# A change to a kernel

A Trainium2 kernel in Tile. Each change is traced through the code before it is run; then its result is given, and at the end why.

## The inputs

From the reference program:

~~~python
D_MODEL = 1024
BATCH = 1
SEQ = 1024
DEPTH = 1
HEAD_DIM = 64
NA_HEADS = 8
NA_WIDTH = NA_HEADS * HEAD_DIM
NA_KH = 8
NA_KW = 16
GRID_W = 64
SWA_Q_HEADS = 8
SWA_KV_HEADS = 2
SWA_WIDTH = SWA_Q_HEADS * HEAD_DIM
SWA_KV_WIDTH = SWA_KV_HEADS * HEAD_DIM
SWA_WINDOW = 128
SWA_BLOCK = 128
ROPE_THETA = 10000.0
MIX_WIDTH = NA_WIDTH + SWA_WIDTH
LN_EPS = 1e-5
MASK_VALUE = -1e30
SECTION_WIDTHS = (NA_WIDTH, NA_WIDTH, NA_WIDTH, NA_WIDTH, SWA_WIDTH, SWA_KV_WIDTH, SWA_KV_WIDTH, SWA_WIDTH)
IN_WIDTH = sum(SECTION_WIDTHS)
SPLIT_POINTS = tuple(sum(SECTION_WIDTHS[:i + 1]) for i in range(len(SECTION_WIDTHS) - 1))
DEEPNORM_ALPHA = (2.0 * DEPTH) ** 0.25
DEEPNORM_BETA = (8.0 * DEPTH) ** -0.25
kernel_name = "hymba_natten_swa_deepnorm_encoder"
_drawn_inputs = setup_inputs
def setup_inputs(seed: int = 0) -> dict:
    key = jax.random.key(seed)
    k_x, k_in, k_rpb, k_sink, k_out, k_g, k_b = jax.random.split(key, 7)
    x = jax.random.normal(k_x, (BATCH, SEQ, D_MODEL), jnp.float32)
    col_scale = jnp.concatenate([
        jnp.ones((2 * NA_WIDTH,), jnp.float32),
        jnp.full((NA_WIDTH,), DEEPNORM_BETA, jnp.float32),
        jnp.ones((NA_WIDTH + SWA_WIDTH + SWA_KV_WIDTH,), jnp.float32),
        jnp.full((SWA_KV_WIDTH,), DEEPNORM_BETA, jnp.float32),
        jnp.ones((SWA_WIDTH,), jnp.float32),
    ])
    w_in = jax.random.normal(k_in, (DEPTH, D_MODEL, IN_WIDTH), jnp.float32) * (D_MODEL ** -0.5) * col_scale
    rel_pos_bias = 0.02 * jax.random.normal(k_rpb, (DEPTH, NA_HEADS, 2 * NA_KH - 1, 2 * NA_KW - 1), jnp.float32)
    sink_logits = 0.5 * jax.random.normal(k_sink, (DEPTH, SWA_Q_HEADS), jnp.float32)
    w_out = jax.random.normal(k_out, (DEPTH, MIX_WIDTH, D_MODEL), jnp.float32) * (MIX_WIDTH ** -0.5) * DEEPNORM_BETA
    ln_gain = 1.0 + 0.02 * jax.random.normal(k_g, (DEPTH, D_MODEL), jnp.float32)
    ln_bias = 0.02 * jax.random.normal(k_b, (DEPTH, D_MODEL), jnp.float32)
    return {"x": x, "w_in": w_in, "rel_pos_bias": rel_pos_bias, "sink_logits": sink_logits,
            "w_out": w_out, "ln_gain": ln_gain, "ln_bias": ln_bias}
def setup_inputs(seed=0):
    import zlib
    import numpy as np
    out = dict(_drawn_inputs(seed))
    spreads = {}
    factors = {'rel_pos_bias': 64.0, 'sink_logits': 64.0, 'ln_gain': 7.316, 'ln_bias': 7.415}
    for name, (base, spread) in spreads.items():
        noise = np.random.default_rng([zlib.crc32(name.encode()), seed]).standard_normal(out[name].shape)
        drawn = base * np.exp(spread * noise) if base else spread * noise
        out[name] = __import__('jax').numpy.asarray(drawn.astype(out[name].dtype))
    for name, factor in factors.items():
        out[name] = (out[name] * factor).astype(out[name].dtype)
    return out
~~~

## The kernel

This version passes the check below.

~~~python
from contextlib import ExitStack
import concourse.bass as bass
import concourse.tile as tile
from concourse import mybir
from concourse.masks import make_identity
F32 = mybir.dt.float32
F32R = mybir.dt.float32r
F16 = mybir.dt.float16
I32 = mybir.dt.int32
AF = mybir.ActivationFunctionType
ALU = mybir.AluOpType
S = 1024
D = 1024
HD = 64
GW = 64
ROWS = 16
KT = D // 128
ALPHA = 2.0 ** 0.25
EPS = 1e-5
NEG = -1e30
PSCALE = 2.0 ** 14
LTT, LPP, BP, BH, BR, ND, NA, NX, F1 = 1, 5, 2, 7, 3, 1, 1, 4, 0.2
NSPLIT, NP = 4, 2
ORDER = ["zb0", "z0", "zb1", "kb", "qb0", "z1", "qb1", "zb2", "qb2", "k0", "qb3", "zb3", "q0", "k1", "q1",
         "k2", "q2", "z2", "k3", "q3", "z3"]
NPRO = 6
FILL = ORDER[NPRO:]
FILL_AT = [0, 8, 17, 25, 33, 41, 49, 57, 66, 74, 81, 89, 97, 105, 112, 120, 123, 126, 128, 131, 134]
ZTAG = {"z3": "zv", "zb3": "zc", "z2": "zs"}
X1AT = 4
VA_AT = [50, 53, 56, 59]
WO_TAG = ("wr", "wr", "wr", "wh", "wl", "wh", "wl", "wh", "wl")
M_AT = [105, 112, 115]
WO_LD = [111, 112, 113, 121, 122, 123, 129, 130, 131]
WIN0 = (0, 8, 24, 40)
WINW = (24, 32, 32, 24)
NKEY = tuple(12 * w for w in WINW)
BOFF = (0, NKEY[0], NKEY[0], NKEY[0] + NKEY[1])
BTOT = 2 * (NKEY[0] + NKEY[1] + NKEY[3])
ROPE_PERM = list(range(0, 16)) + list(range(32, 48)) + list(range(16, 32)) + list(range(48, 64))
SWAP = list(range(16, 32)) + list(range(0, 16))
def hybrid_block(ctx, tc, xT, x, wt, wv, wo, bias, sink, gain, lbias, cos, sin, bmask, out):
    nc = tc.nc
    PS = bass.MemoryType.PSUM
    const = ctx.enter_context(tc.tile_pool(name="const", bufs=1))
    big = ctx.enter_context(tc.tile_pool(name="big", bufs=32))
    wp = ctx.enter_context(tc.tile_pool(name="wp", bufs=3))
    zp = ctx.enter_context(tc.tile_pool(name="zp", bufs=1))
    dram = ctx.enter_context(tc.tile_pool(name="dram", bufs=1, space=bass.MemoryType.DRAM))
    ps2 = ctx.enter_context(tc.tile_pool(name="ps2", bufs=2, space=PS))
    ps1 = ctx.enter_context(tc.tile_pool(name="ps1", bufs=1, space=PS))
    def bank(tag):
        bufs = {"pj": 2, "s": 3, "t": 2, "ot": 1}[tag]
        return (ps1 if bufs == 1 else ps2).tile([128, 512], F32, tag=tag, name=f"ps_{tag}", bufs=bufs)
    vd = dram.tile([4, S, 256], F16, name="vd")
    vwin = [dram.tile([4, ROWS, WINW[b] * 256], F16, name=f"vwin{b}") for b in range(4)]
    def half_tile(name):
        return big.tile([128, 512], F32R, tag="big", name=name)
    xh, xl = {}, {}
    for half in range(2):
        for k in range(KT):
            xh[half, k] = half_tile(f"xh{half}{k}")
            xl[half, k] = half_tile(f"xl{half}{k}")
    zt = {}
    def zslot(name, tag="z"):
        return zp.tile([128, S], F32, tag=tag, name=name, bufs=5 if tag == "z" else 1)
    identf = const.tile([128, 128], F32, name="identf")
    make_identity(nc, identf)
    vb = zp.tile([128, 8, 2, 2, HD], F16, tag="zv", name="vb", bufs=1)
    vsc = const.tile([128, 6], F32, name="vsc")
    vsch = const.tile([128, 6], F32, name="vsch")
    bm = const.tile([128, 384], F32, name="bm")
    sk = const.tile([128, 8], F32, name="sk")
    nsk = const.tile([128, 8], F32, name="nsk")
    raws, parts, tiles = {}, {}, {}
    def stk(kind):
        if kind == "q":
            return tiles["kq"].tile([128, S], F32R, tag="qs", name="qs", bufs=4)
        return tiles["kq"].tile([128, S], F32R, tag="ks", name="ks", bufs=8)
    ENG = ("act", "dve", "pool", "sp")
    queues = {e: [] for e in ENG}
    clock = {"step": None}
    class Op:
        def __init__(self, eng, fn, deps, prio):
            self.eng, self.fn, self.deps, self.step = eng, fn, [d for d in deps if d is not None], None
            self.prio, self.born, self.lag = prio, clock["step"], 2 if eng == "sp" else 0
        def emit(self):
            self.fn()
            self.step = -1 if clock["step"] is None else clock["step"]
    def enq(eng, fn, *deps, prio=1):
        op = Op(eng, fn, deps, prio)
        if clock["step"] is None:
            op.emit()
        else:
            queues[eng].append(op)
        return op
    def pop(eng, n):
        q = queues[eng]
        ready = [op for op in q if all(d.step is not None and d.step + d.lag < clock["step"] for d in op.deps)]
        for op in sorted(ready, key=lambda op: op.prio)[:n]:
            q.remove(op)
            op.emit()
    def need(*ops):
        for op in ops:
            if op.step is None:
                need(*op.deps)
                queues[op.eng].remove(op)
                op.emit()
    NH = 2 * len(ORDER)
    def w_load(m):
        if m < NH:
            raw = wp.tile([128, 4, 128], F32, tag="wr", name=f"wr{m}", bufs=3)
            nc.sync.dma_start(raw, wt[m // 2, m % 2])
            raws[m] = raw
    def w_split(m):
        if m >= NH:
            return
        def hi():
            h = wp.tile([128, 4, 128], F32R, tag="wh", name=f"wh{m}")
            l = wp.tile([128, 4, 128], F32R, tag="wl", name=f"wl{m}")
            parts[m] = (h, l)
            nc.scalar.copy(h, raws[m])
        def lo():
            h, l = parts[m]
            nc.gpsimd.tensor_sub(l, raws.pop(m), h.bitcast(F32))
        o = enq("act", hi, load_ops.get(("w", m)))
        o = enq("pool", lo, o)
        w_ops[m] = o
        load_ops["w", m + 3] = enq("sp", lambda: w_load(m + 3), o)
    w_ops, stk_ops, load_ops = {}, {}, {}
    stks = {}
    def split_q(p, half, src, dep=None):
        sl = slice(512 * half, 512 * half + 512)
        grid = not isinstance(p, str)
        ops = []
        def aps(j):
            if ("q", p, j) not in stks:
                stks["q", p, j] = stk("q")
            t = stks["q", p, j]
            a, o = slice(64 * j, 64 * j + 64), slice(64 - 64 * j, 128 - 64 * j)
            if grid:
                hi, lo = (t[r, sl].rearrange("p (b r c) -> p r b c", b=4, r=8) for r in (a, o))
                return hi, lo, src[a].rearrange("p (r b c) -> p r b c", b=4, r=8)
            return t[a, sl], t[o, sl], src[a]
        def hi(j):
            h, l, v = aps(j)
            nc.scalar.copy(h, v)
        def lo(j):
            h, l, v = aps(j)
            nc.vector.tensor_sub(l, v, h.bitcast(F32))
        prio = 0 if dep is None else 1
        for j in range(2):
            o = enq("act", lambda j=j: hi(j), dep, prio=prio)
            ops.append(enq("dve", lambda j=j: lo(j), o, prio=prio))
        stk_ops.setdefault(p, []).extend(ops)
        return ops
    def split_k(p, half, src, dep=None):
        sl = slice(512 * half, 512 * half + 512)
        ops, dup = [], []
        def aps(j):
            if ("kh", p, j) not in stks:
                stks["kh", p, j] = stk("kh")
                stks["kl", p, j] = stk("kl")
            return (stks["kh", p, j], stks["kl", p, j],
                    slice(64 * j, 64 * j + 64), slice(64 - 64 * j, 128 - 64 * j))
        def hi(j):
            h, l, a, o = aps(j)
            nc.scalar.activation(h[a, sl], src[a], AF.Copy, scale=0.125)
        def lo(j):
            h, l, a, o = aps(j)
            nc.vector.scalar_tensor_tensor(l[a, sl], src[a], 0.125, h[a, sl].bitcast(F32),
                                           op0=ALU.mult, op1=ALU.subtract)
        def dup_(j, w):
            h, l, a, o = aps(j)
            t = (h, l)[w]
            nc.gpsimd.tensor_copy(t[o, sl], t[a, sl])
        prio = 0 if dep is None else 1
        for j in range(2):
            o1 = enq("act", lambda j=j: hi(j), dep, prio=prio)
            o2 = enq("dve", lambda j=j: lo(j), o1, prio=prio)
            ops.append(o2)
            dup.append(enq("pool", lambda j=j: dup_(j, 0), o1))
            dup.append(enq("pool", lambda j=j: dup_(j, 1), o2))
        stk_ops.setdefault(p, []).extend(dup)
        return ops
    def rope(ps, half):
        live = clock["step"] is not None
        sl = slice(512 * half, 512 * half + 512)
        eng, mul = ("pool", nc.gpsimd) if live else ("dve", nc.vector)
        raw = tiles["ap"].tile([128, 512], F32, tag="va", name="rp_raw", bufs=5)
        sw = tiles["ap"].tile([128, 512], F32, tag="va", name="rp_sw", bufs=5)
        o1 = enq("act", lambda: nc.scalar.copy(raw, ps), prio=0)
        o2 = enq("dve", lambda: nc.vector.stream_shuffle(sw, raw, SWAP), o1)
        o3 = enq(eng, lambda: mul.tensor_mul(raw, raw, tiles["cos"][:, sl]), o2)
        o4 = enq(eng, lambda: mul.tensor_mul(sw, sw, tiles["sin"][:, sl]), o2)
        o5 = enq(eng, lambda: mul.tensor_add(raw, raw, sw), o3, o4)
        return raw, o1, o5
    def evac(name, half, ps):
        sl = slice(512 * half, 512 * half + 512)
        kind = name.rstrip("0123")
        p = int(name[-1]) if name[-1].isdigit() else 0
        if kind in ("kb", "qb"):
            raw, o1, o5 = rope(ps, half)
            if kind == "kb":
                split_k("b", half, raw, o5)
            else:
                split_q(f"b{p}", half, raw, o5)
            return [o1]
        if kind == "k":
            return split_k(p, half, ps)
        if kind == "q":
            return split_q(p, half, ps)
        e = 4 + p if kind == "zb" else p
        if half == 0:
            zt[e] = zslot(f"z{e}", ZTAG.get(name, "z"))
        if name in ORDER[:3]:
            nc.scalar.activation(zt[e][:, sl], ps, AF.Silu)
            return []
        o = enq("act", lambda: nc.scalar.activation(zt[e][:, sl], ps, AF.Tanh, scale=0.5), prio=0)
        o2 = enq("dve", lambda: nc.vector.scalar_tensor_tensor(
            zt[e][:, sl], zt[e][:, sl], 1.0, ps, op0=ALU.add, op1=ALU.mult), o, prio=0)
        stk_ops.setdefault(name, []).append(o2)
        return [o2]
    def z_col(e):
        c = e if e < 4 else 4 + (e - 4) // 2
        return (vsc if e in (4, 0, 5) else vsch)[:, c:c + 1]
    groups = []
    def new_group():
        if len(groups) >= 2:
            need(*groups[-2])
        return bank("pj")
    def project(name):
        n = ORDER.index(name)
        w_split(2 * n + 2)
        for half in range(2):
            ps = new_group()
            for k in range(KT):
                if k % 4 == 0:
                    need(w_ops[2 * n + k // 4])
                h, l = parts[2 * n + k // 4]
                if half == 1 and k == 4:
                    w_split(2 * n + 3)
                for i, (a, b) in enumerate(((h, xh), (h, xl), (l, xh))):
                    nc.tensor.matmul(ps, a[:, k % 4, :], b[half, k],
                                     start=(k == 0 and i == 0), stop=(k == KT - 1 and i == 2))
                    if not (k == KT - 1 and i == 2):
                        yield
            groups.append(evac(name, half, ps))
            yield
    fill = []
    def pump_all(names):
        fill.extend(project(n) for n in names)
        pump(10 ** 6)
    def pump(n):
        while n > 0 and fill:
            try:
                next(fill[0])
                n -= 1
            except StopIteration:
                fill.pop(0)
    with ExitStack() as vctx:
        vp = vctx.enter_context(tc.tile_pool(name="vp", bufs=2))
        vw = vctx.enter_context(tc.tile_pool(name="vw", bufs=1))
        wvh, wvl = [], []
        warm = vp.tile([128, 512], F16, name="warm", bufs=1)
        nc.vector.memset(warm, 0.0)
        ps = bank("ot")
        for _ in range(6):
            nc.tensor.matmul(ps, warm[:, :128], warm, start=True, stop=True)
        def load_x(half, k, cuts=(0, 512)):
            raw = vp.tile([128, 512], F32, tag="xr", name="xraw", bufs=4)
            for a, b in zip(cuts, cuts[1:]):
                nc.sync.dma_start(raw[:, a:b], xT[half, k, :, a:b])
                yield
            for a, b in zip(cuts, cuts[1:]):
                (nc.scalar.copy if len(cuts) == 2 else nc.vector.tensor_copy)(xh[half, k][:, a:b], raw[:, a:b])
                yield
            for a, b in zip(cuts, cuts[1:]):
                nc.vector.tensor_sub(xl[half, k][:, a:b], raw[:, a:b], xh[half, k][:, a:b].bitcast(F32))
                yield
        def load_wv(k, cuts=(0, 640)):
            raw = vp.tile([128, 640], F32, tag="wvr", name="wvraw", bufs=3)
            for a, b in zip(cuts, cuts[1:]):
                nc.sync.dma_start(raw[:, a:b], wv[k, :, a:b])
                yield
            h = vw.tile([128, 640], F32R, name=f"wvh{k}")
            l = vw.tile([128, 640], F32R, name=f"wvl{k}")
            wvh.append(h)
            wvl.append(l)
            for a, b in zip(cuts, cuts[1:]):
                nc.scalar.copy(h[:, a:b], raw[:, a:b])
                yield
            for a, b in zip(cuts, cuts[1:]):
                nc.vector.tensor_sub(l[:, a:b], raw[:, a:b], h[:, a:b].bitcast(F32))
                yield
        def interleave(*gens):
            gens = list(gens)
            while gens:
                gens = [g for g in gens if next(g, g) is not g]
        def v_mms(ps, t, a, k, passes=(0, 1, 2)):
            ts = slice(128 * (t % 4), 128 * (t % 4) + 128)
            cs = slice(320 * a, 320 * a + 320)
            for i in passes:
                lh, rh = ((xh, wvh), (xl, wvh), (xh, wvl))[i]
                nc.tensor.matmul(ps[:, :320], lh[t // 4, k][:, ts], rh[k][:, cs],
                                 start=(k == 0 and i == 0), stop=(k == KT - 1 and i == 2))
        v32 = [vw.tile([128, 640], F32, name=f"v32_{t}") for t in range(8)]
        vmax = vw.tile([128, 640], F32, name="vmax")
        nc.vector.memset(vmax, 0.0)
        def v_out(ps, t, a):
            cs = slice(320 * a, 320 * a + 320)
            nc.scalar.copy(v32[t][:, cs], ps[:, :320])
            nc.vector.scalar_tensor_tensor(vmax[:, cs], v32[t][:, cs], -1.0, vmax[:, cs], op0=ALU.mult, op1=ALU.max)
            nc.vector.tensor_max(vmax[:, cs], vmax[:, cs], v32[t][:, cs])
        tags = ("pj", "pj", "s", "s", "t", "t", "s", "ot")
        banks = [bank(t) for t in tags]
        with tc.manual_schedule():
            first = load_wv(0, (0, 320, 640)), load_x(0, 0, (0, 256, 512))
            for i in (0, 1, 1):
                next(first[i])
            interleave(*first)
            interleave(load_wv(1), load_x(0, 1))
            for k in range(KT):
                if k + 2 < KT:
                    interleave(load_wv(k + 2), load_x(0, k + 2))
                if k >= X1AT:
                    interleave(load_x(1, 2 * (k - X1AT)))
                    interleave(load_x(1, 2 * (k - X1AT) + 1))
                for ps in ([0], [1], [2]) if k == 0 else ([0, 1, 2],):
                    for a in range(2):
                        for t in range(4):
                            v_mms(banks[2 * t + a], t, a, k, ps)
            for m in range(3):
                w_load(m)
            w_split(0)
            w_split(1)
            for nm, src, tag in (("cos", cos, "zc"), ("sin", sin, "zs")):
                tiles[nm] = zslot(nm, tag)
                nc.sync.dma_start(tiles[nm], src)
            nc.sync.dma_start(bm, bmask)
            nc.sync.dma_start(sk, sink)
            nc.vector.tensor_scalar_mul(nsk, sk, -1.0)
            for i in range(8):
                v_out(banks[i], i // 2, i % 2)
            for i in range(8):
                ps = bank(tags[i])
                for k in range(KT):
                    v_mms(ps, 4 + i // 2, i % 2, k)
                v_out(ps, 4 + i // 2, i % 2)
        pump_all(["zb0"])
        cm = vw.tile([128, 5], F32, name="cm")
        p2 = vw.tile([128, 5], F32, name="p2")
        ss = vw.tile([128, 2, 5], F32, name="ss")
        for i0, i1 in ((0, 4), (4, 5)):
            ps = bank("s")
            for i in range(i0, i1):
                nc.tensor.transpose(ps[:, 128 * (i - i0):128 * (i - i0) + 128], vmax[:, 128 * i:128 * i + 128], identf)
            nc.vector.tensor_reduce(cm[:, i0:i1], ps[:, :128 * (i1 - i0)].rearrange("p (i c) -> p i c", c=128),
                                    axis=mybir.AxisListType.X, op=ALU.max)
        nc.vector.tensor_scalar_max(cm, cm, 2.0 ** -100)
        nc.vector.tensor_scalar(p2.bitcast(I32), cm.bitcast(I32), 0x7F800000, None, op0=ALU.bitwise_and)
        nc.vector.tensor_scalar_mul(ss[:, 1, :], p2, 2.0 ** -14)
        nc.vector.reciprocal(ss[:, 0, :], ss[:, 1, :])
        nc.vector.tensor_scalar_mul(ss[:, 1, :], ss[:, 1, :], 1.0 / PSCALE)
        scr = vw.tile([128, 640], F32, name="scr")
        for i0, i1 in ((0, 4), (4, 5)):
            ps = bank("s")
            for i in range(i0, i1):
                nc.tensor.transpose(ps[:, 128 * (i - i0):128 * (i - i0) + 128],
                                    ss[:, 0, i:i + 1].to_broadcast([128, 128]), identf)
            nc.vector.tensor_copy(scr[:, 128 * i0:128 * i1], ps[:, :128 * (i1 - i0)])
        nc.vector.tensor_copy(vsc[:, 0:4], ss[:, 1, 0:4])
        for j in range(2):
            for d in range(2):
                nc.vector.tensor_copy(vsc[64 * d:64 * d + 64, 4 + j:5 + j], ss[64 * j:64 * j + 64, 1, 4:5])
        nc.vector.tensor_scalar_mul(vsch, vsc, 0.5)
        for t in range(8):
            vt = vp.tile([128, 10, 2, HD], F16, tag="vt", name=f"vt{t}", bufs=3)
            v3 = v32[t].rearrange("p (h e) -> p h e", e=HD)
            nc.vector.tensor_mul(v32[t], v32[t], scr)
            nc.scalar.copy(vt[:, :, 0, :], v3)
            nc.vector.tensor_sub(vt[:, :, 1, :], v3, vt[:, :, 0, :])
            nc.gpsimd.tensor_scalar_mul(vb[:, t], vt[:, 8:10], 1.0)
            nc.sync.dma_start(
                vd[:, 128 * t:128 * t + 128, :].rearrange("q p e -> p q e"),
                vt[:, 0:8].rearrange("p (q h) i e -> p q (h i e)", h=2))
        for b in range(4):
            nc.sync.dma_start(vwin[b], vd.rearrange("q (r c) e -> q r (c e)", c=GW)[
                :, :, 256 * WIN0[b]:256 * (WIN0[b] + WINW[b])])
    tiles["kq"] = ctx.enter_context(tc.tile_pool(name="kq", bufs=4, reuse_waits="tile"))
    actx = ExitStack()
    ap = actx.enter_context(tc.tile_pool(name="ap", bufs=3, reuse_waits="tile"))
    tiles["ap"] = ap
    va = {}
    def gather_v(p, b):
        w = WINW[b]
        t = ap.tile([128, 4, 256], F16, tag="va", name=f"va{p}_{b}", bufs=5)
        bulk["last"] = bulk["step"]
        nc.sync.dma_start(t[:4 * w], vwin[b][p].rearrange("(g i) (c e) -> (i c) g e", g=4, e=256))
        va[p, b] = t
    def unit_list():
        us = []
        for p in range(4):
            for j in range(2):
                for i in range(8):
                    us.append(("b", p, j, i, i % 2 == 1))
        for p in range(4):
            for j in range(2):
                for b in range(4):
                    for half in range(2):
                        us.append(("a", p, j, (b, half), half == 1))
        return us
    units = unit_list()
    split = [ap.tile([128, 3, 2, 128], F16, name=f"split{i}", bufs=1) for i in range(NSPLIT)]
    sns = [ap.tile([128, 388], F32, name=f"sn{i}", bufs=1) for i in range(2)]
    for t in split:
        nc.gpsimd.memset(t, 0.0)
    LD = 4
    bulk = {"last": None, "step": None}
    st = {}
    on = {}
    def geom(u):
        g, p, j, t, _ = u
        if g == "a":
            b, half = t
            w = WINW[b]
            return NKEY[b], [4 * w] * 3
        lo, hi = max(t - 1, 0), min(t + 2, 8)
        return 128 * (hi - lo), [128] * (hi - lo)
    def stage_load(u):
        g, p, j, t, _ = u
        n, _c = geom(u)
        if g == "a":
            b, half = t
            if half == 0 and b != 2:
                bulk["last"] = clock["step"] + 1
                bt = ap.tile([128, 2, 384], F32, tag="bs", name="bias", bufs=BR)
                o = 2 * BOFF[b]
                nc.sync.dma_start(bt[:, :, :n], bias[2 * p + j, :, o:o + 2 * n].rearrange("p (h n) -> p h n", h=2))
                st["bias"] = bt
            st[u, "b"] = st["bias"][:, half, :n]
    def stage_qk(u):
        g, p, j, t, _ = u
        n, _c = geom(u)
        ps = bank("s")
        if g == "a":
            b, half = t
            q = stks["q", p, j][:, 512 * half + 128 * b:512 * half + 128 * b + 128]
            sl = [stks[w, p, j].rearrange("p (r c) -> p r c", c=GW)[
                :, 4 * half:4 * half + 12, WIN0[b]:WIN0[b] + WINW[b]] for w in ("kh", "kl")]
            bias_t = st.pop((u, "b"))
            init = 3e38
        else:
            q = stks["q", f"b{p}", j][:, 128 * t:128 * t + 128]
            lo = max(t - 1, 0) * 128
            kv = p // 2
            sl = [stks[w, "b", kv][:, lo:lo + n] for w in ("kh", "kl")]
            bias_t = bm[:, 128 if t == 0 else 0:(128 if t == 0 else 0) + n]
            h = 2 * p + j
            init = nsk[:, h:h + 1]
        nc.tensor.matmul(ps[:, :n], q, sl[0], start=True, stop=False)
        nc.tensor.matmul(ps[:, :n], q, sl[1], start=False, stop=True)
        s0 = sns[units.index(u) % 2]
        sn = s0[:, 384 - n:]
        if g == "b" and t < 2:
            nc.vector.tensor_copy(s0[:, 384:385], nsk[:, h:h + 1])
        nm = ap.tile([128, 1], F32, tag="nm", name="nm", bufs=6)
        nc.vector.tensor_tensor_reduce(sn[:, :n], ps[:, :n], bias_t, -1.0, init,
                                       op0=ALU.add, op1=ALU.min, accum_out=nm)
        st[u, "sn"] = sn
        st[u, "ps"] = ps
        st[u, "nm"] = nm
    def stage_exp(u):
        n, _c = geom(u)
        m = n + 1 if u[0] == "b" else n
        sn, nm = st.pop((u, "sn")), st.pop((u, "nm"))
        pt = st.pop((u, "ps"))
        k = units.index(u) % 4
        if k == 0:
            st["sm"] = ap.tile([128, 4], F32, tag="sm", name="sm", bufs=4)
        sm = st["sm"]
        st[units.index(u) // 4, "sm"] = sm
        nc.scalar.activation(pt[:, :m], sn[:, :m], AF.Exp, bias=nm, scale=-1.0, accum_out=sm[:, k:k + 1])
        st[u, "p"] = pt
    def stage_tr(u):
        g, p, j, t, _ = u
        n, ch = geom(u)
        pt = st.pop((u, "p"))
        c, m = ch[0], len(ch)
        hl = split[units.index(u) % NSPLIT]
        src = pt[:, :n].rearrange("p (k c) -> p k c", c=c)
        nc.scalar.activation(hl[:, :m, 0, :c], src, AF.Copy, scale=PSCALE)
        nc.vector.scalar_tensor_tensor(hl[:, :m, 1, :c], src, PSCALE, hl[:, :m, 0, :c],
                                       op0=ALU.mult, op1=ALU.subtract)
        tr = ap.tile([128, 6, 128], F16, tag="tr", name="tr", bufs=BH)
        nc.sync.dma_start(tr[:, :2 * m, :], hl[:, :m].rearrange("p k i c -> p (k i c)"), transpose=True)
        st[u, "tr"] = tr
    def quad(q):
        g, p, j, t, _ = units[4 * q]
        return g, p, j, t // 4 if g == "b" else t[0] // 2
    def stage_pv(q):
        ps = st[q, "o"] = bank("t")
        for m in range(4):
            u = units[4 * q + m]
            g, p, j, t, _ = u
            n, ch = geom(u)
            tr = st.pop((u, "tr"))
            c = ch[0]
            mms = []
            for i in range(len(ch)):
                if g == "a":
                    b, half = t
                    v = [va[p, b][:c, i + half, 128 * j + 64 * e:128 * j + 64 * e + 64] for e in range(2)]
                else:
                    v = [vb[:, max(t - 1, 0) + i, p // 2, e, :] for e in range(2)]
                ph, pl = tr[:c, 2 * i, :], tr[:c, 2 * i + 1, :]
                mms += [(ph, v[0]), (ph, v[1]), (pl, v[0])]
            for i, (a, b_) in enumerate(mms):
                nc.tensor.matmul(ps[:, HD * m:HD * m + HD], a, b_, start=(i == 0), stop=(i == len(mms) - 1))
    def stage_on(q):
        g, p, j, h = quad(q)
        ps = st.pop((q, "o"))
        ri = ap.tile([128, 4], F32, tag="ri", name="ri", bufs=4)
        nc.vector.reciprocal(ri, st.pop((q, "sm")))
        if j == 0:
            on[g, p, h] = ap.tile([128, 4, 2, HD], F32, tag="on", name="on", bufs=2)
        nc.vector.tensor_mul(on[g, p, h][:, :, j, :], ps[:, :4 * HD].rearrange("p (m e) -> p m e", e=HD),
                             ri.unsqueeze(2).to_broadcast([128, 4, HD]))
    def stage_ot(q):
        g, p, j, h = quad(q)
        if j == 0:
            return
        need(*stk_ops.get(f"zb{p}" if g == "b" else f"z{p}", ()))
        ps = bank("ot")
        o = on.pop((g, p, h))
        for i in range(4):
            nc.tensor.transpose(ps[:, 128 * i:128 * i + 128], o[:, i].rearrange("p h e -> p (h e)"), identf)
        if g == "b":
            z = zt[4 + p][:, 512 * h:512 * h + 512]
            nc.vector.scalar_tensor_tensor(z, ps, z_col(4 + p), z, op0=ALU.mult, op1=ALU.mult)
        else:
            for i in range(2):
                b = 2 * h + i
                z = zt[p].rearrange("p (r c) -> p r c", c=GW)[:, :, 16 * b:16 * b + 16]
                src = ps[:, 256 * i:256 * i + 256].rearrange("p (r c) -> p r c", c=16)
                nc.vector.scalar_tensor_tensor(z, src, z_col(p), z, op0=ALU.mult, op1=ALU.mult)
    pump_all(ORDER[1:NPRO])
    fill.extend(project(n) for n in FILL)
    FILL_N = [48] * len(FILL) + [9] * 5
    pumped = [0]
    def pump_to(u):
        n = 0
        for k, c in enumerate(FILL_N):
            u0, u1 = FILL_AT[k], FILL_AT[k + 1]
            n += int(c * min(max((u - u0) / (u1 - u0), 0), 1))
        pump(n - pumped[0])
        pumped[0] = max(n, pumped[0])
    mh, ml = {}, {}
    EO = (4, 5, 6, 7, 0, 1, 2, 3)
    def m_alloc(e, pair):
        mh[e], ml[e] = (stk(pair) for _ in range(2))
    def m_split(e, sl, hi, lo):
        hi(mh[e][:, sl], zt[e][:, sl])
        lo(ml[e][:, sl], zt[e][:, sl], mh[e][:, sl].bitcast(F32))
    WO_SEQ = [(e, a) for a in range(2) for e in EO[:3]] + [(e, a) for e in EO[3:] for a in range(2)]
    wo_parts = {}
    wo_raw = {}
    def wo_load(n):
        if n < 16:
            raw = wp.tile([128, 512], F32, tag=WO_TAG[n % 9], name=f"wor{n}", bufs=3)
            e, a = WO_SEQ[n]
            nc.sync.dma_start(raw, wo[e, :, 512 * a:512 * a + 512])
            wo_raw[n] = raw
    wo_ops = {}
    def wo_split(n):
        def hi():
            wo_parts[n] = [half_tile(f"wo{w}{n}") for w in "hl"]
            copy = nc.vector.tensor_copy if clock["step"] is None else nc.scalar.copy
            copy(wo_parts[n][0], wo_raw[n])
        def lo():
            h, l = wo_parts[n]
            eng.tensor_sub(l, wo_raw.pop(n), h.bitcast(F32))
        eng, q = (nc.vector, "dve") if n % 3 == 2 else (nc.gpsimd, "pool")
        o = enq("act" if clock["step"] is not None else "dve", hi, load_ops.get(("wo", n)))
        o = enq(q, lo, o)
        wo_ops[n] = o
        if n >= 6:
            wo_load(n + 9)
    m_ops = {}
    def m_queue(e):
        m_alloc(e, "q" if e == 6 else "k")
        m_ops[e] = []
        for h in (slice(0, 512), slice(512, S)):
            o = enq("act", lambda h=h: nc.scalar.copy(mh[e][:, h], zt[e][:, h]))
            m_ops[e].append(enq("pool", lambda h=h: nc.gpsimd.tensor_sub(
                ml[e][:, h], zt[e][:, h], mh[e][:, h].bitcast(F32)), o))
    LT, LP = LTT, LPP
    LO = LP + 4
    NU = len(units)
    def out_mms(t, a, ps, es, c=None):
        w = 512 if c is None else 256
        o = 0 if c is None else 256 * c
        ts, cs = slice(128 * t, 128 * t + 128), slice(o, o + w)
        ps = ps[:, o:o + w]
        for e in es:
            n = WO_SEQ.index((e, a))
            if n in wo_ops:
                need(wo_ops[n], *m_ops.get(e, ()))
            woh, wol = wo_parts[n]
            for i, (lh, rh) in enumerate(((mh[e], woh), (mh[e], wol), (ml[e], woh))):
                nc.tensor.matmul(ps, lh[:, ts], rh[:, cs],
                                 start=(e == EO[0] and i == 0), stop=(e == EO[-1] and i == 2))
                yield
    obank = {}
    def out_head(t, halves, tag):
        for a in halves:
            if tag == "pj":
                obank[t, a] = new_group()
                groups.append([])
            else:
                obank[t, a] = bank(tag)
        for e in EO[:3]:
            for a in halves:
                yield from out_mms(t, a, obank[t, a], [e])
    def final():
        actx.close()
        fp = ctx.enter_context(tc.tile_pool(name="fp", bufs=2, reuse_waits="tile"))
        eps = fp.tile([128, 1], F32, name="eps", bufs=1)
        nc.vector.memset(eps, EPS)
        m_alloc(7, "k")
        m_alloc(0, "k")
        m_alloc(1, "q")
        for e in (2, 3):
            mh[e] = fp.tile([128, S], F32R, name=f"mh{e}", bufs=1)
            ml[e] = fp.tile([128, S], F32R, name=f"ml{e}", bufs=1)
        for n in range(9, 15):
            wo_load(n)
        for e in EO[3:]:
            m_split(e, slice(0, 512), nc.scalar.copy, nc.vector.tensor_sub)
            for n in (WO_SEQ.index((e, 0)), WO_SEQ.index((e, 1))):
                wo_split(n)
        for e in EO[3:]:
            m_split(e, slice(512, S), nc.scalar.copy, nc.vector.tensor_sub)
        gb, bb = zslot("gb"), zslot("bb")
        nc.sync.dma_start(gb, gain.partition_broadcast(128))
        nc.sync.dma_start(bb, lbias.partition_broadcast(128))
        xrs, stats = {}, {}
        def x_load(t):
            if t < 8:
                xrs[t] = fp.tile([128, D], F32, tag="xr", name="xr", bufs=NX)
                nc.sync.dma_start(xrs[t], x[t])
        def residual(t, a, ps, c=None):
            if a == 0:
                stats[t] = fp.tile([128, 4, 6], F32, tag="stats", name="stats")
            for k in range(2) if t == 7 and c is None else (c,):
                w = 512 if k is None else 256
                o = 0 if k is None else 256 * k
                xv = xrs[t][:, 512 * a + o:512 * a + o + w]
                nc.vector.scalar_tensor_tensor(xv, xv, ALPHA, ps[:, o:o + w], op0=ALU.mult, op1=ALU.add)
                nc.vector.bn_stats(stats[t][:, a if k is None else 2 * a + k, :], xv)
        def row_stats(t):
            mv = fp.tile([128, 2], F32, tag="mv", name="mv")
            nc.vector.bn_aggr(mv, stats[t][:, :4 if t == 7 else 2, :])
            sd = fp.tile([128, 1], F32, tag="sd", name="sd")
            nc.scalar.activation(sd, mv[:, 1:2], AF.Sqrt, bias=eps)
            return mv, sd
        def row_scale(mv, sd):
            rstd = fp.tile([128, 1], F32, tag="rstd", name="rstd")
            nc.vector.reciprocal(rstd, sd)
            nmr = fp.tile([128, 1], F32, tag="nmr", name="nmr")
            nc.vector.scalar_tensor_tensor(nmr, mv[:, 0:1], -1.0, rstd, op0=ALU.mult, op1=ALU.mult)
            return rstd, nmr
        def norm_last(t):
            ts = slice(128 * t, 128 * t + 128)
            xr = xrs[t]
            mv, sd = row_stats(t)
            h0, h1, h2 = slice(0, 448), slice(448, 736), slice(736, 1024)
            nc.vector.scalar_tensor_tensor(xr[:, h0], xr[:, h0], mv[:, 0:1], gb[:, h0], op0=ALU.subtract, op1=ALU.mult)
            rstd, nmr = row_scale(mv, sd)
            for h in (h2, h1):
                nc.scalar.activation(xr[:, h], xr[:, h], AF.Identity, bias=nmr, scale=rstd)
            nc.vector.scalar_tensor_tensor(xr[:, h0], xr[:, h0], rstd, bb[:, h0], op0=ALU.mult, op1=ALU.add)
            nc.sync.dma_start(out[ts, h0], xr[:, h0])
            for h, eng in ((h2, nc.gpsimd), (h1, nc.vector)):
                eng.tensor_mul(xr[:, h], xr[:, h], gb[:, h])
                eng.tensor_add(xr[:, h], xr[:, h], bb[:, h])
            nc.sync.dma_start(out[ts, h1], xr[:, h1])
            nc.scalar.dma_start(out[ts, h2], xr[:, h2])
        def norm(t):
            ts = slice(128 * t, 128 * t + 128)
            xr = xrs[t]
            mv, sd = row_stats(t)
            h0, h1 = slice(0, 512), slice(512, 1024)
            nc.vector.scalar_tensor_tensor(xr[:, h0], xr[:, h0], mv[:, 0:1], gb[:, h0], op0=ALU.subtract, op1=ALU.mult)
            rstd, nmr = row_scale(mv, sd)
            nc.scalar.activation(xr[:, h1], xr[:, h1], AF.Identity, bias=nmr, scale=rstd)
            nc.vector.scalar_tensor_tensor(xr[:, h0], xr[:, h0], rstd, bb[:, h0], op0=ALU.mult, op1=ALU.add)
            nc.sync.dma_start(out[ts, h0], xr[:, h0])
            nc.gpsimd.tensor_mul(xr[:, h1], xr[:, h1], gb[:, h1])
            nc.gpsimd.tensor_add(xr[:, h1], xr[:, h1], bb[:, h1])
            nc.sync.dma_start(out[ts, h1], xr[:, h1])
        for t in range(NX):
            x_load(t)
        for t, a, tag in ((1, 1, "t"), (2, 1, "t"), (3, 1, "ot")):
            obank[t, a] = bank(tag)
            list(out_mms(t, a, obank[t, a], EO[:3]))
        for e in EO[3:]:
            for t in range(4):
                for a in range(2):
                    list(out_mms(t, a, obank[t, a], [e]))
                    if e == EO[-1]:
                        residual(t, a, obank[t, a])
                        if a == 0 and t > 0:
                            norm(t - 1)
                            x_load(t - 1 + NX)
        tags = iter(("pj", "pj", "s", "s", "t", "t", "s", "ot"))
        for t in range(4, 7):
            for a in range(2):
                ps = bank(next(tags))
                list(out_mms(t, a, ps, EO))
                residual(t, a, ps)
                if a == 0:
                    norm(t - 1)
                    x_load(t - 1 + NX)
        ps = bank(next(tags))
        list(out_mms(7, 0, ps, EO))
        residual(7, 0, ps)
        norm(6)
        for c in range(2):
            ps = bank(next(tags) if c == 0 else "pj")
            list(out_mms(7, 1, ps, EO, c))
            residual(7, 1, ps, c)
        norm_last(7)
    fill.extend(out_head(t, (a,), tag) for t, a, tag in ((0, 0, "pj"), (1, 0, "pj"), (3, 0, "s"), (2, 0, "s"), (0, 1, "s")))
    clock["step"] = 0
    with tc.manual_schedule():
        for i in range(-LD, NU + LO):
            if 0 <= i + LD < NU:
                stage_load(units[i + LD])
            if i < 0:
                continue
            clock["step"] = i
            per, h = divmod(i, 16)
            bulk["step"] = i
            if i in VA_AT:
                gather_v(0, VA_AT.index(i))
            if i in WO_LD:
                n = WO_LD.index(i)
                load_ops["wo", n] = enq("sp", lambda n=n: wo_load(n))
            if i - 3 in WO_LD[:6]:
                wo_split(WO_LD.index(i - 3))
            if i in M_AT:
                m_queue(4 + M_AT.index(i))
            if bulk["last"] != i or (queues["sp"] and i - queues["sp"][0].born > 2):
                pop("sp", 1)
            if i < NU:
                u = units[i]
                if u[3] in (0, (0, 0)) and u[2] == 0:
                    need(*stk_ops[f"b{u[1]}" if u[0] == "b" else u[1]])
                stage_qk(u)
            q, m = divmod(i - LP - 3, 4)
            if m == 0 and 0 <= q - 1 < NU // 4:
                stage_ot(q - 1)
            if m == 0 and 0 <= q < NU // 4:
                stage_pv(q)
            if 0 <= i - LT < NU:
                stage_tr(units[i - LT])
            pump_to(i + F1)
            if m in (0, 2) and 0 <= q < NU // 4:
                g, p, j, h = quad(q)
                if g == "a" and j == 1 and p < 3:
                    gather_v(p + 1, 2 * h + m // 2)
            if m == 1 and 0 <= q < NU // 4:
                stage_on(q)
            pop("dve", ND if i < M_AT[1] else 2)
            if i < NU:
                stage_exp(units[i])
            pop("act", NA if i < M_AT[0] else 2)
            pop("pool", NP)
            pump_to(i + 1)
        pump(10 ** 6)
        need(*[op for q in queues.values() for op in q])
        clock["step"] = None
        final()
def _host(inputs):
    import numpy as np
    x = np.asarray(inputs["x"])[0]
    w = np.asarray(inputs["w_in"])[0]
    rpb = np.asarray(inputs["rel_pos_bias"])[0]
    arr = {}
    arr["xT"] = np.ascontiguousarray(x.T.reshape(8, 128, 2, 512).transpose(2, 0, 1, 3))
    arr["x"] = np.ascontiguousarray(x.reshape(8, 128, 1024))
    offs = np.cumsum([0, 512, 512, 512, 512, 512, 128, 128, 512])
    perm = np.array(ROPE_PERM)
    perm2 = np.concatenate([perm, 64 + perm])
    cols = {}
    for p in range(4):
        r = np.arange(128 * p, 128 * p + 128)
        cols[f"q{p}"], cols[f"k{p}"], cols[f"z{p}"] = offs[0] + r, offs[1] + r, offs[3] + r
        cols[f"qb{p}"], cols[f"zb{p}"] = offs[4] + 128 * p + perm2, offs[7] + r
    cols["kb"] = offs[5] + perm2
    idx = np.concatenate([cols[n] for n in ORDER])
    arr["wt"] = np.ascontiguousarray(w[:, idx].reshape(2, 4, 128, 21, 128).transpose(3, 0, 2, 1, 4))
    vidx = np.concatenate([offs[2] + np.arange(512), offs[6] + np.arange(128)])
    arr["wv"] = np.ascontiguousarray(w[:, vidx].reshape(8, 128, 640))
    arr["wo"] = np.ascontiguousarray(np.asarray(inputs["w_out"])[0].reshape(8, 128, 1024))
    bt = np.full((8, 128, BTOT), NEG, np.float32)
    rr, cc = np.divmod(np.arange(128), 16)
    for half in range(2):
        for b in (0, 1, 3):
            r, c = rr + 8 * half, cc + 16 * b
            kr = np.repeat(np.arange(12) + 4 * half, WINW[b])
            kc = np.tile(np.arange(WINW[b]) + WIN0[b], 12)
            r0, c0 = np.clip(r - 4, 0, 8), np.clip(c - 8, 0, 48)
            ok = ((kr[None] >= r0[:, None]) & (kr[None] < r0[:, None] + 8)
                  & (kc[None] >= c0[:, None]) & (kc[None] < c0[:, None] + 16))
            pi, ki = np.nonzero(ok)
            o = 2 * BOFF[b] + half * NKEY[b]
            bt[:, pi, o + ki] = rpb[:, kr[ki] - r[pi] + 7, kc[ki] - c[pi] + 15]
    arr["bias"] = bt
    arr["sink"] = np.ascontiguousarray(np.broadcast_to(np.asarray(inputs["sink_logits"]), (128, 8)))
    arr["gain"] = np.ascontiguousarray(np.asarray(inputs["ln_gain"])[0])
    arr["lbias"] = np.ascontiguousarray(np.asarray(inputs["ln_bias"])[0])
    inv = (10000.0 ** (-np.arange(0, 64, 2).astype(np.float64) / 64)).astype(np.float32)
    ang = np.arange(1024, dtype=np.float32)[None, :] * inv[:, None]
    c, s = np.cos(ang.astype(np.float64)), np.sin(ang.astype(np.float64))
    f = np.concatenate([np.arange(16), np.arange(16), np.arange(16, 32), np.arange(16, 32)])
    sg = np.tile(np.repeat([-1.0, 1.0], 16), 2)
    arr["cos"] = np.tile(c[f], (2, 1)).astype(np.float32)
    arr["sin"] = np.tile(s[f] * sg[:, None], (2, 1)).astype(np.float32)
    d = np.arange(384)[None, :] - 128 - np.arange(128)[:, None]
    arr["bmask"] = np.where(np.abs(d) <= 128, 0.0, NEG).astype(np.float32)
    return arr
_NAMES = ["xT", "x", "wt", "wv", "wo", "bias", "sink", "gain", "lbias", "cos", "sin", "bmask"]
def kernel(**inputs):
    import concourse.bacc as bacc
    from concourse.bass_utils import run_bass_kernel_spmd
    host = _host(inputs)
    nc = bacc.Bacc("TRN2", target_bir_lowering=False, num_devices=1)
    arrays, args = {}, []
    for name in _NAMES:
        a = host[name]
        arrays[f"in_{name}"] = a
        args.append(nc.dram_tensor(f"in_{name}", a.shape, mybir.dt.from_np(a.dtype), kind="ExternalInput").ap())
    o = nc.dram_tensor("out_0", (1024, 1024), F32, kind="ExternalOutput").ap()
    with tile.TileContext(nc, schedule_with_timeline_sim=True) as tc, ExitStack() as ctx:
        hybrid_block(ctx, tc, *args, o)
    r = run_bass_kernel_spmd(nc, [arrays], core_ids=[0])
    return r.results[0]["out_0"].reshape(1, 1024, 1024)
~~~

## The check

Each version is built for the chip and then run in the instruction-level simulator with its race detector on. The run must end, and the outputs must be finite and agree with the reference within bounds. A version can fail by a data race, a semaphore race, a deadlock, NaN or inf, wrong values, a read of memory that it has not written, or a refusal by the build. The simulator fills memory that was never written with NaN and refuses most reads of bytes that still belong to an earlier tile. Tile gives a tile its slot at its first write; tiles of one tag take their slots in the order in which the code first writes them, while other ready work may be reordered; a deadlock over slots is found when the kernel is built.

## Change 1, to the kernel above

~~~diff
--- before.py
+++ after.py
@@ -25,13 +25,13 @@
          "k2", "q2", "z2", "k3", "q3", "z3"]
 NPRO = 6
 FILL = ORDER[NPRO:]
-FILL_AT = [0, 8, 17, 25, 33, 41, 49, 57, 66, 74, 81, 89, 97, 105, 112, 120, 123, 126, 128, 131, 134]
+FILL_AT = [0, 8, 17, 25, 33, 41, 49, 57, 66, 74, 81, 89, 97, 105, 112, 121, 128, 132, 135]
 ZTAG = {"z3": "zv", "zb3": "zc", "z2": "zs"}
 X1AT = 4
 VA_AT = [50, 53, 56, 59]
 WO_TAG = ("wr", "wr", "wr", "wh", "wl", "wh", "wl", "wh", "wl")
-M_AT = [105, 112, 115]
-WO_LD = [111, 112, 113, 121, 122, 123, 129, 130, 131]
+M_AT = [105, 112, 115, 121]
+WO_LD = [106, 109, 112, 122, 129, 130, 131, 132, 133]
 WIN0 = (0, 8, 24, 40)
 WINW = (24, 32, 32, 24)
 NKEY = tuple(12 * w for w in WINW)
@@ -546,7 +546,7 @@
                 nc.vector.scalar_tensor_tensor(z, src, z_col(p), z, op0=ALU.mult, op1=ALU.mult)
     pump_all(ORDER[1:NPRO])
     fill.extend(project(n) for n in FILL)
-    FILL_N = [48] * len(FILL) + [9] * 5
+    FILL_N = [48] * len(FILL) + [18, 18, 12]
     pumped = [0]
     def pump_to(u):
         n = 0
@@ -562,7 +562,7 @@
     def m_split(e, sl, hi, lo):
         hi(mh[e][:, sl], zt[e][:, sl])
         lo(ml[e][:, sl], zt[e][:, sl], mh[e][:, sl].bitcast(F32))
-    WO_SEQ = [(e, a) for a in range(2) for e in EO[:3]] + [(e, a) for e in EO[3:] for a in range(2)]
+    WO_SEQ = [(e, a) for a in range(2) for e in EO[:4]] + [(e, a) for e in EO[4:] for a in range(2)]
     wo_parts = {}
     wo_raw = {}
     def wo_load(n):
@@ -584,7 +584,7 @@
         o = enq("act" if clock["step"] is not None else "dve", hi, load_ops.get(("wo", n)))
         o = enq(q, lo, o)
         wo_ops[n] = o
-        if n >= 6:
+        if n >= 4:
             wo_load(n + 9)
     m_ops = {}
     def m_queue(e):
@@ -612,34 +612,35 @@
                                  start=(e == EO[0] and i == 0), stop=(e == EO[-1] and i == 2))
                 yield
     obank = {}
-    def out_head(t, halves, tag):
-        for a in halves:
+    def out_head(ts, es, tag):
+        for t in ts:
             if tag == "pj":
-                obank[t, a] = new_group()
+                obank[t, 0] = new_group()
                 groups.append([])
-            else:
-                obank[t, a] = bank(tag)
-        for e in EO[:3]:
-            for a in halves:
-                yield from out_mms(t, a, obank[t, a], [e])
+            elif tag is not None:
+                obank[t, 0] = bank(tag)
+        for e in es:
+            for t in ts:
+                yield from out_mms(t, 0, obank[t, 0], [e])
     def final():
         actx.close()
         fp = ctx.enter_context(tc.tile_pool(name="fp", bufs=2, reuse_waits="tile"))
         eps = fp.tile([128, 1], F32, name="eps", bufs=1)
         nc.vector.memset(eps, EPS)
-        m_alloc(7, "k")
         m_alloc(0, "k")
         m_alloc(1, "q")
         for e in (2, 3):
             mh[e] = fp.tile([128, S], F32R, name=f"mh{e}", bufs=1)
             ml[e] = fp.tile([128, S], F32R, name=f"ml{e}", bufs=1)
-        for n in range(9, 15):
+        for n in range(9, 13):
             wo_load(n)
-        for e in EO[3:]:
+        for n in range(4, 8):
+            wo_split(n)
+        for e in EO[4:]:
             m_split(e, slice(0, 512), nc.scalar.copy, nc.vector.tensor_sub)
             for n in (WO_SEQ.index((e, 0)), WO_SEQ.index((e, 1))):
                 wo_split(n)
-        for e in EO[3:]:
+        for e in EO[4:]:
             m_split(e, slice(512, S), nc.scalar.copy, nc.vector.tensor_sub)
         gb, bb = zslot("gb"), zslot("bb")
         nc.sync.dma_start(gb, gain.partition_broadcast(128))
@@ -701,10 +702,10 @@
             nc.sync.dma_start(out[ts, h1], xr[:, h1])
         for t in range(NX):
             x_load(t)
-        for t, a, tag in ((1, 1, "t"), (2, 1, "t"), (3, 1, "ot")):
-            obank[t, a] = bank(tag)
-            list(out_mms(t, a, obank[t, a], EO[:3]))
-        for e in EO[3:]:
+        for t, tag in ((0, "s"), (1, "t"), (2, "t"), (3, "ot")):
+            obank[t, 1] = bank(tag)
+            list(out_mms(t, 1, obank[t, 1], EO[:4]))
+        for e in EO[4:]:
             for t in range(4):
                 for a in range(2):
                     list(out_mms(t, a, obank[t, a], [e]))
@@ -731,7 +732,7 @@
             list(out_mms(7, 1, ps, EO, c))
             residual(7, 1, ps, c)
         norm_last(7)
-    fill.extend(out_head(t, (a,), tag) for t, a, tag in ((0, 0, "pj"), (1, 0, "pj"), (3, 0, "s"), (2, 0, "s"), (0, 1, "s")))
+    fill.extend((out_head((0, 1), EO[:3], "pj"), out_head((2, 3), EO[:3], "s"), out_head(range(4), EO[3:4], None)))
     clock["step"] = 0
     with tc.manual_schedule():
         for i in range(-LD, NU + LO):
@@ -746,8 +747,8 @@
                 gather_v(0, VA_AT.index(i))
             if i in WO_LD:
                 n = WO_LD.index(i)
-                load_ops["wo", n] = enq("sp", lambda n=n: wo_load(n))
-            if i - 3 in WO_LD[:6]:
+                load_ops["wo", n] = enq("sp", lambda n=n: wo_load(n), w_ops.get(NH - 3 + n))
+            if i - 3 in WO_LD[:4]:
                 wo_split(WO_LD.index(i - 3))
             if i in M_AT:
                 m_queue(4 + M_AT.index(i))
~~~

### Trace

1. Hunks in order.
- `FILL_AT`, `M_AT`, `WO_LD`: z3's projection now spans steps 112..121, three head windows follow, e=7 gets a queued split at 121, and wo loads start at 106, 109, 112, 122. Touches, among others, tags `wr`, `wh`, `wl`, `ks`, `big`.
- `FILL_N`: head counts 18, 18, 12.
- `WO_SEQ`: four e per half are grouped first.
- `wo_split`: `if n >= 4` chains the load of n+9.
- `out_head`: several t share one generator; banks `pj`, `s`, or none.
- `final()`: `m_alloc(7)` goes; loads 9..12; splits 4..7; then EO[4:].
- Head in `final()`: the a=1 banks come from `s`, `t`, `t`, `ot`.
- `fill.extend`: three heads.
- wo loads get a dependency `w_ops.get(NH - 3 + n)`; `WO_LD[:4]` splits in the loop, three steps after each listed load.

2. Counts of the heads. `out_head((0,1), EO[:3], "pj")` yields 2·3·3 = 18, the `s` head 18, the last 4·1·3 = 12. These match `[18, 18, 12]`. `FILL_AT` has 19 entries for 18 windows. The indices agree.

3. `WO_SEQ`: 0..3 = (4,0),(5,0),(6,0),(7,0); 4..7 = (4..7,1); 8..15 = (0,0),(0,1),..,(3,1). `final()` splits 4..7, then 8..15 through EO[4:]. Loads: the loop issues 0..8, `final()` 9..12, and splits 4, 5, 6 call loads 13, 14, 15. Every raw is loaded before its split. The sequence closes.

4. Does the new dependency find its key? Projections yield 48 each. `w_split(39)` runs in k3 at step 103, `w_split(40)` at the start of q3 (105), and `w_split(41)` in q3's second half at 110. At 106, 109, 112 the keys 39, 40, 41 exist, so wor0..2 follow the last readers of raws 39..41. For n ≥ 3 the key is absent and `Op` filters None. The `wr` tag closes.

5. Where do the split results land? `wo_parts[n] = [half_tile(f"wo{w}{n}") for w in "hl"]` uses tag `big`, `bufs=32`. The 32 `xh`/`xl` tiles fill all 32 slots. Each x tile is read by every projection up to the last one, z3: half 0 reads `xh[0,k]`, `xl[0,k]` and half 1 the rest. So no slot can be freed before z3's first k finishes. z3 starts only in step 112: `pump_to(112)` at the end of step 111 stops at exactly 48·14.

6. When is the first `hi` emitted? wo0's load is queued at 106. At 106 `stage_load(units[110])` is unit a46, b=3, half 0, so `bulk["last"] = 106` and the `sp` pop is skipped; load 42 was popped at 105 and load 43 was born at 105. Load 43 depends on w40's lo. At 105 ACT pops the two prio-0 k3 half-1 copies, at 106 the two m_queue(4) copies, and at 107 w40's hi; its lo is at 108, so load 43 is ready only at 109. At 107 the `sp` pop therefore takes wo0. `lag` is 2, so `hi` is ready at 110.

7. At 109 ACT pops both q3 half-0 copies: `pump_to(108.2)` reaches int(48·3.2/7) = 21 yields and `pump_to(109)` reaches 27, so that evacuation is queued at the end of 108 with prio 0. At 110 `wo_split(0)`'s `hi`, queued at 109, is the next ready ACT op. It is emitted in step 110, after `stage_exp(units[110])`. Before the change the loads were at 111, 112, 113 and the splits at 114 onwards, when z3 had issued 12 matmuls, k = 0..3, so those slots had seen their last read.

8. Is the early write only a stall? The ACT copy at 110 waits for a `big` slot, hence for z3's matmuls at 112. `tc.manual_schedule()` makes ACT issue in the written order, so everything later on ACT waits too. Does z3's first matmul need anything behind that copy?

9. First test, `stage_qk`. `s` has 3 buffers: qk(112) reuses qk(109)'s bank, whose `stage_tr` was emitted at 110 before the ACT pop. Its q operand for p=3, j=0 uses columns 0..127, written by q3 half 0; the lo for j=0 is popped from DVE at 110. So qk(112) is not blocked by those. The pv at 112 uses units 104..107, whose ACT work precedes 110. Neither closes a cycle.

10. Second test, z3's own bank. `new_group()` takes `bank("pj")`, two buffers, so z3 half 0 reuses the bank of q3 half 0. That bank is free after both q3 half-0 lo subtractions on DVE, which read `src` in PSUM. `ND` is 1 while `i < M_AT[1]` = 112: the lo of j=0 goes at 110, that of j=1 at 111.

11. In step 111 the code first runs `stage_tr(units[110])`: an ACT copy into `hl`, then on DVE `scalar_tensor_tensor(hl[:, :m, 1, :c], src, PSCALE, hl[:, :m, 0, :c], ...)`, which reads that copy's result. Only afterwards does `pop("dve", 1)` emit the j=1 lo. DVE also issues in the written order, so j=1's lo waits for the `stage_tr` instruction, which waits for ACT.

12. The cycle: ACT's wo0 copy (step 110) waits for an x slot, freed by z3's matmuls (step 112); those wait for the `pj` bank, freed by q3's j=1 lo on DVE (111); that stands behind `stage_tr(110)` on DVE, which waits for the ACT copy of `stage_tr(110)`, which stands behind wo0's copy. Could another `big` slot serve? All 32 belong to x tiles that z3 reads, and wo0 is the first new tile of the tag. Could `need` pull the lo forward? `need` in `new_group` runs at 112, after the j=1 lo was already emitted. `manual_schedule` keeps the written order, as its name and the hand-built queues indicate; its internals are not printed. A builder that allocates in the global written order gets stuck even sooner, at the copy.

13. Remaining places. `ks` has 8 buffers: m4, m5, m7 and m0 need 8 after the attention k tiles; e=6 and e=1 use `qs`. `m_queue(7)` at 121 reads `zt[7]`, finished with the b phase. The third `s` bank for (0,1) is taken in `final()`, after the two head banks. wor3 at 122 reuses a `wh` slot last read by q3. No other fault appears.

14. Weighing: the early `wo_split(0)` writes into a full `big` pool before the last projection has read any of it, and ACT, DVE and PE then wait on each other. This comes before any numeric effect, since dependencies are tracked and the slot is never handed over early. The forecast is a slot deadlock, most likely found at build.

Verdict before the run: it deadlocks (chance of passing: 7 in 100).

### Result

The version deadlocked.

~~~text
DeadlockException: Deadlock detected!
Tile woh0_4642 (needed by I-4644, InstTensorCopy from kernel.py::579) is waiting for a slot of tag 'big' of pool 'big' (bufs=32); all of that tag's slots are held by xh00_80, xh01_82, xh02_84, xh03_86, xh04_88, xh05_90, xh06_92, xh07_94, xh10_96, xh11_98, xh12_100, xh13_102, xh14_104, xh15_106, xh16_108, xh17_110, xl00_81, xl01_83, xl02_85, xl03_87, xl04_89, xl05_91, xl06_93, xl07_95, xl10_97, xl11_99, xl12_101, xl13_103, xl14_105, xl15_107, xl16_109, xl17_111.
Tile ps_pj_4727 (needed by I-4728, InstMatmult from kernel.py::244) is waiting for a slot of tag 'pj' of pool 'ps2' (bufs=2); all of that tag's slots are held by ps_pj_4479, ps_pj_4598.
If the tiles on a line above must be live at the same time, raise bufs= for their tag or give some of them another tag.
  line 847, in kernel: with tile.TileContext(nc, schedule_with_timeline_sim=True) as tc, ExitStack() as ctx:
~~~

## Trying a fix

Steps 6 and 12 found it: woh0_4642, for I-4644, finds all 32 'big' slots held by x tiles; ps_pj_4727, for z3's I-4728, lacks a 'pj' slot. The three-step offset on load 106 sets it off; splits must follow z3's first reads, and loads may stay early.

~~~diff
--- before.py
+++ after.py
@@ -749,6 +749,6 @@
                 n = WO_LD.index(i)
                 load_ops["wo", n] = enq("sp", lambda n=n: wo_load(n), w_ops.get(NH - 3 + n))
-            if i - 3 in WO_LD[:4]:
-                wo_split(WO_LD.index(i - 3))
+            if i - 8 in WO_LD[:4]:
+                wo_split(WO_LD.index(i - 8))
             if i in M_AT:
                 m_queue(4 + M_AT.index(i))
~~~

Splits queue at 114, 117, 120 and 130. Before the ACT pop of 114, z3 has issued 11 matmuls, so k = 0..2 have freed six slots in program order, enough for splits 0 to 2. wo3 is registered at 130, before the last head starts in 132, so its lookup works. The risk is a second slot or bank fault behind this one; the recounts of 'ks', 'qs', 'wr' and 's' close. Chance of passing: 88 in 100.

The patched version passed the check.

The run confirms that later splits remove the deadlock and that no second fault shows; it was not run on a chip. It does not show that five more steps are needed for each split: wo2, from 115 to 120, and wo3, from 125 to 130, already followed z3's first reads. The patch cures the fault and keeps the early loads. It moves the first two splits from 109 and 112 to 114 and 117, inside z3's steps.

## Why change 1 failed

The deciding rule comes from the message and the code: when all slots of its tag are held, a new tile gets one only when an earlier tile is released, so the last reader of that tile must not wait behind the new write. Before the change `WO_LD` started at 111. Its first split was queued at 114, two steps after z3 began, and that order protected these lines.

On a chip. The build stops while the instructions are being ordered, so no program exists and nothing reaches a chip.

The trace in hindsight. The forecast was right. Steps 5 to 7 and 10 to 12 decided it.

Step 5 says "no slot can be freed before z3's first k finishes". `xl[0,0]` is last read by the second of that k's three matmuls, so its slot could go one matmul earlier.

Step 6 says "its lo is at 108, so load 43 is ready only at 109". In 108 Pool's two pops go to a k3 dup and the second `m_queue(4)` subtraction, so that lo is at 109 and load 43 is ready at 110. The wo0 load still goes at 107.

Step 12's remark on a builder in "global written order" was a guess. The trace named no second fault, and the patched version passed without one.

To carry over. When a queued load or split is moved earlier in a hand-ordered schedule, check that its output's tag has a slot that is free or whose last reader is already issued. If it has none, follow the in-order engine queues to see whether that reader waits behind the new instruction.
